# A change to a kernel

A Trainium2 kernel in raw Bass. Each change is traced through the code before it is run; then its result is given, and at the end why.

## The inputs

From the reference program:

~~~python
D_MODEL = 1024
BATCH = 1
SEQ = 512
DEPTH = 1
N_MIXERS = 2
RMS_EPS = 1e-6
DN_HEAD_DIM = 128
DN_HEADS = D_MODEL // DN_HEAD_DIM
DN_WIDTH = DN_HEADS * DN_HEAD_DIM
DN_CONV = 4
DN_CHUNK = 64
DN_IN = 4 * DN_WIDTH + 2 * DN_HEADS
SWA_HEAD_DIM = 64
SWA_HEADS = D_MODEL // SWA_HEAD_DIM
SWA_KV_HEADS = SWA_HEADS // 8
SWA_GROUP = SWA_HEADS // SWA_KV_HEADS
SWA_QKV = (SWA_HEADS + 2 * SWA_KV_HEADS) * SWA_HEAD_DIM
WINDOW = 128
SWA_BLOCK = WINDOW
NUM_BUCKETS = 32
MAX_DISTANCE = 128
D_FF = 4 * D_MODEL
N_DN_LAYERS = (DEPTH + N_MIXERS - 1) // N_MIXERS
N_SWA_LAYERS = DEPTH // N_MIXERS
NSA_HEADS = 8
NSA_KV_GROUPS = 2
NSA_HPG = NSA_HEADS // NSA_KV_GROUPS
NSA_HEAD_DIM = 64
NSA_WIDTH = NSA_HEADS * NSA_HEAD_DIM
NSA_KV_WIDTH = NSA_KV_GROUPS * NSA_HEAD_DIM
CMP_BLOCK = 32
CMP_STRIDE = 16
CMP_HIDDEN = 128
SLC_BLOCK = 64
SLC_TOPK = 16
WINDOW_2 = 512
N_BRANCH = 3
FORCED_SCORE = 1.0e4
MLA_HEADS = 8
MLA_NOPE_DIM = 64
MLA_ROPE_DIM = 32
MLA_V_DIM = 64
Q_BLOCK = 128
def setup_inputs(seed=0):
    out = dict(first_inputs(seed))
    for name, value in second_inputs(seed + 1).items():
        if name != "x":
            out[name + "_2"] = value
    return out
def setup_inputs(seed=0):
    import zlib
    import numpy as np
    out = dict(_drawn_inputs(seed))
    spreads = {}
    factors = {'norm_mix': 2.87,
     'norm_mlp': 3.322,
     'norm_final': 3.005,
     'dn_norm_w': 4.762,
     'ada_b_2': 8.0,
     'norm_g_2': 8.0,
     'cmp_pos_2': 8.0,
     'cmp_k_w1_2': 7.184,
     'cmp_k_w2_2': 6.742,
     'q_norm_g_2': 8.0,
     'w_q_up_2': 3.256,
     'kv_norm_g_2': 8.0,
     'final_norm_g_2': 2.818}
    for name, (base, spread) in spreads.items():
        noise = np.random.default_rng([zlib.crc32(name.encode()), seed]).standard_normal(out[name].shape)
        drawn = base * np.exp(spread * noise) if base else spread * noise
        out[name] = __import__('jax').numpy.asarray(drawn.astype(out[name].dtype))
    for name, factor in factors.items():
        out[name] = (out[name] * factor).astype(out[name].dtype)
    return out
~~~

## The kernel

This version passes the check below. Parts that the changes do not touch are left out, as marked.

~~~python
import itertools
from contextlib import ExitStack
import numpy as np
import concourse.bass as bass
from concourse import mybir
P = 128
D = 1024
T = 512
KT = D // P
CH = T // P
H = 8
FF = 4 * D
# ... lines 13 to 41 left out
N_NSA, N_STEPS = 64, 96
# ... lines 43 to 51 left out
def step_fill(i):
    if i < 2:
        return 6, 0
    return 4, 1 if Z_FIRST <= i < N_NSA and i % 4 else 2
def unit_hooks():
    hooks, made = {}, 0
    for i in range(Z_LAST):
        made += sum(step_fill(i))
# ... lines 60 to 68 left out
JOBS = {"rot ks": ("dve", "sin ks"), "turn vs": ("dve", "post vs"), "rot q0": ("dve", "sin q0"),
# ... lines 70 to 74 left out
        "block scores 1": ("dve", "scaled 1"), "latent sums": ("dve", "latent base"), "block turned 0": ("act", "ev block 0"),
        "block turned 1": ("act", "ev block 1"), "latent root 0": ("dve", "cq 1"), "latent root 1": ("dve", "ckv"),
# ... lines 77 to 142 left out
def build(nc, A, out, const_cols, const2_cols):
# ... lines 144 to 146 left out
    with ctx:
# ... lines 148 to 319 left out
        ps = ctx.enter_context(nc.psum_tensor("ps", [P, 8, T], F32))
# ... lines 321 to 325 left out
        for name in """ident_in const_in nm_in nm_tr nm_col ones_set ba_hi eps_set x_sq x_rms x_inv x_dg xtr xev rs_ps x_f h_hi h_lo vec_in vec_tr vec_col out_done w_hi w_lo w_used n_sq n_acc
# ... lines 327 to 334 left out
            e_sq e_add at_s at_mask at_max at_neg at_exp at_scale at_t at_tev at_lo at_o at_inv at_coef at_part at_done
# ... lines 336 to 342 left out
        STEPS = {
            "pe": ["mlp sums", "mlp across", "modulation", "positions turned", "square sums 2", "root 2 across",
                "rot ks", "turn vs", "rot q0", "turn gate", "rot kr", "rot kw", "turn vw", "square sums 1",
                "root 1 across", "rot q1", "swap k", "hidden k", "swap v", "hidden v", "rot q2", "second layer",
                "rotate kc", "rot q3", "block scores 0", "block scores 1", "latent sums", "block turned 0",
                "block turned 1", "latent root 0", "latent root 1", "block values 0", "block values 1",
# ... lines 349 to 370 left out
            "dve": ["mlp mean", "mlp inv", "mlp h 0", "mlp h 1", "mlp low 0", "mlp h 2", "mlp h 3", "mlp low 2",
# ... lines 372 to 376 left out
                "post kw", "post vw", "x base", "x normed 0", "x normed 1", "x normed 2", "sin q1", "post q1",
# ... lines 378 to 380 left out
                "sum inv", "coef", "probs", "latent base q", "latent base", "z 0", "cq 0", "cq 1", "ckv",
# ... lines 382 to 414 left out
        def after(eng, who, name):
            eng.wait_ge(s[who + "_steps"], step_count(who, name))
# ... lines 417 to 436 left out
        def step_key(i):
            if i < N_NSA:
                return "nsa", i // 16, i // 4 % 2, i // 8 % 2, i % 4
            return "mla", (i - N_NSA) // 4, None, None, i % 4
# ... lines 441 to 449 left out
        def combined(p):
            return (p + 1) // 4 if p < N_NSA // 2 else N_NSA // 8 + p - N_NSA // 2 + 1
# ... lines 452 to 496 left out
        def _(sp):
# ... lines 498 to 523 left out
            def decay_rows(use):
                if 2 <= use < H:
                    sp.wait_ge(s["clamped"], use - 1)
                elif use in (H, H + 1):
                    sp.wait_ge(s["clamped"], use - 1)
                elif use > H + 1:
# ... lines 530 to 550 left out
            for n in range(5, DN_UNITS + KT):
                if n < 8:
                    pass
                elif n < DN_UNITS:
# ... lines 555 to 614 left out
            def load_two(name):
# ... lines 616 to 622 left out
                elif name == "gk":
                    sp.dma_start(stage[:, slot, :, 0:MN], w_in2_T[:, :, AT_GATE:AT_GATE + MN]).then_inc(w_in[slot], 16)
                    sp.dma_start(stage[:, slot, :, MN:MD], w_in2_T[:, :, AT_KR:AT_KR + MR]).then_inc(w_in[slot], 16)
                elif name in ("oC", "oD"):
                    sp.dma_start(stage[:, slot, :, :].rearrange("p m c -> p (m c)"), w_out2_T[:, KH + 2 + (name == "oD"), :])\
                        .then_inc(w_in[slot], 16)
                elif name[0] == "o":
# ... lines 630 to 639 left out
            for name in UNITS2:
# ... lines 641 to 654 left out
                if name == "z6":
                    after(sp, "pe", "block turned 1")
# ... lines 657 to 672 left out
        def _(act):
# ... lines 674 to 801 left out
            def o_first(h, c):
# ... lines 803 to 805 left out
                elif h:
# ... lines 807 to 935 left out
            for m in range(KT):
                if m < KT - RING:
                    next_hi(U_MLP + (QUARTERS - 1) * 16 + KT + m, (U_MLP + m) % RING)
                elif m < KT - 1:
# ... lines 940 to 953 left out
            def taken(name):
# ... lines 955 to 959 left out
                elif name[0] == "c":
# ... lines 961 to 1019 left out
                kind, e, b, g, qt = step_key(i)
                keys, coef = (qt + 1) * P, ainv[:, i % 4:i % 4 + 1]
                act.wait_ge(s["at_inv"], i + 1)
                if kind == "nsa":
                    at = (g * 4 + e) * 3 + 1 + b
                    if i == 0:
                        after(act, "dve", "gates")
                    coef = acoef[:, i % 4:i % 4 + 1]
                    act.activation(coef, ainv[:, i % 4:i % 4 + 1], ACT.Copy, scale=gate2[:, qt, at:at + 1]).then_inc(s["at_coef"], 1)
                    act.wait_ge(s["at_coef"], i + 1)
                act.activation(prob[:, i % 2, 0:keys], prob[:, i % 2, 0:keys], ACT.Copy, scale=coef).then_inc(s["at_scale"], 1)
            def turned(i):
                act.wait_ge(s["at_t"], i + 1)
                if i >= 4:
                    act.wait_ge(s["at_o"], i // 2 - 1)
                act.activation(turned_tile(0, i), ps[:, 4, 0:(i % 4 + 1) * P], ACT.Copy).then_inc(s["at_tev"], 1)
            def block_tanh(w):
                name = f"hidden {'kv'[w]}"
                after(act, "pe", name)
                done(act.activation(hid[:, w, 0], aux_bank(name)[:, 0:2 * NCP].rearrange("p (g n) -> p g n", g=2),
                                    ACT.Tanh, scale=0.5), f"tanh {'kv'[w]}")
            def mix_high(k):
                after(act, "dve", f"mixed {k}")
                if k == 0:
                    act.wait_ge(s["w_used"], N2["z7"] + 1)
                done(act.activation(hhi[:, k], gated[:, k % 2], ACT.Copy), f"mix high {k}")
            def jobs(i):
                if i == 0:
                    value_high(1, "vw")
                if i == 2:
                    after(act, "pe", "root 1 across")
                    done(act.activation(rr1[:, :], aux_bank("root 1 across"), ACT.Copy), "ev root 1")
                if i in (12, 16):
                    block_tanh((12, 16).index(i))
                if i == 32:
                    after(act, "dve", "less max")
                    done(act.activation(csc[:, :, :], csc[:, :, :], ACT.Exp), "block exp")
                if i == 28:
                    after(act, "act", "ev cq1")
                    for w in range(2):
                        done(act.activation(csq[w][:, :], cn[:, w], ACT.Square), f"square cq{w}")
                if i == 32:
                    after(act, "act", "ev ckv")
                    done(act.activation(csq[2][:, :], cn[:, 2], ACT.Square), "square ckv")
                if i in (37, 38):
                    g = i - 37
                    after(act, "pe", f"block turned {g}")
                    done(act.activation(cpT[:, g], aux_bank(f"block turned {g}"), ACT.Copy), f"ev block {g}")
                if i in VALUE_STEP:
                    n = VALUE_STEP.index(i)
                    after(act, "pe", f"latent values {n}")
                    if n == 2:
                        after(act, "pool", "cos up 0")
                    if n == 4:
                        after(act, "dve", "mixed 3")
                    done(act.activation(v_mla[n // 4][:, n % 4, :, 0:DK], aux_bank(f"latent values {n}")[:, 0:4 * DK].rearrange("p (h d) -> p h d", h=4),
                                        ACT.Copy), f"latent values {n}")
                if i in ROPE_STEP:
                    g = ROPE_STEP.index(i)
                    after(act, "pe", f"q rope {g}")
                    if g:
                        after(act, "dve", "z 7")
                    done(act.activation(qraw[g][:, :], aux_bank(f"q rope {g}"), ACT.Copy), f"ev q rope {g}")
                for j in range(QH // 2):
                    for what, dst in enumerate((qm, km)):
                        if i == PAIR_STEP[j] + what:
                            name = f"{'qk'[what]} up {j}"
                            after(act, "pe", name)
                            if what and j < 2:
                                after(act, "pool", "key rows")
                            else:
                                act.wait_ge(s["at_s"], 32 * (j + 1) if j < 2 else N_NSA + 8 * (j - 1))
                            for r in range(2):
                                ins = act.activation(dst[group(r), 2 * j % 4 + r], aux_bank(name)[group(r)], ACT.Copy)
                            done(ins, f"ev {name}")
                if i in (70, 71):
                    for k in ((i - 70) * 2, (i - 70) * 2 + 1):
                        mix_high(k)
                if i in (76, 84, 92):
                    mix_high(4 + (76, 84, 92).index(i))
# ... lines 1100 to 1111 stand in the diff
                done(act.activation(hhi[:, KT - 1, tokens(x)], mixed(KT - 1)[:, tokens(x)], ACT.Copy), f"mix high {KT - 1} {x}")
            def squares(e, x):
                after(act, "pe", f"back {e} {x}")
                for c in (2 * x, 2 * x + 1):
                    if e:
                        after(act, "act", f"squares {e - 1} {c}")
                    done(act.activation(squared[:, c], ps[:, BACK_BANKS[e][x], c % 2 * BACK:(c % 2 + 1) * BACK],
                                        ACT.Square, accum_out=row_sums[:, c, e:e + 1]), f"squares {e} {c}")
            def out_root(x):
                after(act, "dve", f"row sums {x}")
                after(act, "act", "root table")
                done(act.activation(row_mean[:, 1, 2 * x:2 * x + 2], row_mean[:, 0, 2 * x:2 * x + 2], ACT.Sqrt,
                                    scale=1.0 / D, bias=K["eps"][:, 0:1]), f"out root {x}")
            def rows_scaled(c):
                after(act, "dve", f"out inv {c // 2}")
                done(act.activation(y[:, c, 0:D - BACK], y[:, c, 0:D - BACK], ACT.Copy, scale=row_mean[:, 2, c:c + 1]), f"y {c}")
            last_high(0)
            done(act.activation(row_mean[:, 3, 0:1], K["eps"][:, 0:1], ACT.Sqrt), "root table")
            last_high(1)
            for e in range(4):
                squares(e, 0)
            out_root(0)
            squares(0, 1)
            rows_scaled(0)
            squares(1, 1)
            rows_scaled(1)
            squares(2, 1)
            squares(3, 1)
            out_root(1)
            rows_scaled(2)
        @block.gpsimd
        def _(pool):
            def split_lo(n, slot, cols=P, ks=KT):
                pool.wait_ge(s["ba_hi"], 1) if known(n, 0) else pool.wait_ge(s["w_hi"], n)
                pool.tensor_tensor(wlo[:, slot, 0:ks, 0:cols], stage[:, slot, 0:ks, 0:cols], whi[:, slot, 0:ks, 0:cols],
                                   ALU.subtract).then_inc(s["w_lo"], 1)
            pool.memset(epsc[:, :], EPS).then_inc(s["eps_set"], 1)
            pool.memset(ones0[:, :], 1.0).then_inc(s["ones_set"], 1)
            for t in (lev32, lev64, inv, turned32, turned64):
                pool.memset(t[:, :, :], 0.0).then_inc(s["zeroed"], 1)
            pool.memset(invT[:, :, :, :], 0.0).then_inc(s["zeroed"], 1)
            pool.memset(blocks[:, :, :], 0.0).then_inc(s["zeroed"], 1)
            pool.memset(half_power[:, :], -0.5).then_inc(s["zeroed"], 1)
            pool.wait_ge(s["zeroed"], 8)
            pool.memset(blocks[:, :, :].rearrange("p r j -> p (r j)")[:, 0:BLK * BLK:BLK + 1], 1.0).then_inc(s["zeroed"], 1)
            pool.wait_ge(w_in[0], 16)
            pool.tensor_copy(whi[:, 0, :, 0:BA_N], stage[:, 0, :, 0:BA_N]).then_inc(s["ba_hi"], 1)
            split_lo(0, 0, BA_N)
            split_lo(1, 1)
            for n in range(2, 4):
                split_lo(n, n)
            def next_split(name):
                n = UNIT[name] + RING
                split_lo(n, n % RING)
            def clamp(h):
                pool.wait_ge(gcr_in[h % 2], h // 2 * 16 + 16)
                if h >= 2:
                    pool.wait_ge(s["low_ready"], h - 1)
                for c in range(CH):
                    ins = pool.tensor_scalar(dec[:, h % 2, c, :], gcrow[:, h % 2, c * P:(c + 1) * P], gcs[:, h, c:c + 1], 0.0,
                                             ALU.subtract, ALU.max)
                ins.then_inc(s["clamped"], 1)
            split_lo(RING, 0)
            for h in range(H):
                if h == 1:
                    clamp(0)
                if h:
                    clamp(h)
                next_split(f"k{h}")
            next_split("q0")
            next_split("v0")
            pool.wait_ge(s["k_norm"], 4 * H)
            pool.tensor_tensor(krs[:, :, :].rearrange("p h c -> p (h c)"), kss[:, :, :].rearrange("p h c -> p (h c)"),
                               half_power[:, :], ALU.pow).then_inc(s["k_root"], 1)
            for h in range(H - 2):
                next_split(f"z{h}")
            def out_low(h):
                pool.wait_ge(s["g_hi"], h + 1)
                pool.tensor_tensor(alo[0][:, h], gf[:, :], ahi[0][:, h], ALU.subtract).then_inc(s["g_lo"], 1)
            def out_power(h):
# ... lines 1192 to 1276 left out
            for i in range(N_STEPS):
                spine_units(i)
                if i == 1:
                    after(pool, "dve", "x base")
# ... lines 1281 to 1286 left out
                if i == 38:
                    after(pool, "dve", "latent base")
# ... lines 1289 to 1303 left out
        def _(dve):
# ... lines 1305 to 1667 left out
            for m in range(KT):
# ... lines 1669 to 1673 left out
                elif m < KT - 1:
# ... lines 1675 to 1702 left out
            after(dve, "pe", "positions turned")
# ... lines 1704 to 1811 left out
            def block_out(i, k):
                after(dve, "pe", f"block values {k}")
                dve.wait_ge(s["at_done"], combined((i - 5) // 2))
                done(dve.tensor_tensor(o_nsa[:, k, :], o_nsa[:, k, :], aux_bank(f"block values {k}"), ALU.add), f"block out {k}")
            def latent_base():
                after(dve, "pe", "latent sums")
                bank = aux_bank("latent sums")
                done(dve.tensor_scalar(lbase[:, 0:CH], bank[:, 0:CH], 4.0, EPS, ALU.mult, ALU.add), "latent base q")
                done(dve.tensor_scalar(lbase[:, CH:2 * CH], bank[:, CH:2 * CH], 8.0, EPS, ALU.mult, ALU.add), "latent base")
# ... lines 1821 to 1828 left out
            def mix(k):
                dve.wait_ge(s["at_done"], combined(N_NSA // 2 - 1 if k < 4 else N_NSA // 2 + 4 * (k - 3) - 1))
# ... lines 1831 to 1834 left out
            def out_sum(name):
# ... lines 1836 to 1840 left out
                elif name[1] != "A":
# ... lines 1842 to 1849 left out
            def most(i):
# ... lines 1851 to 1860 left out
                dve.tensor_scalar(aneg[:, c], amax[:, c], -(SCALE if i < N_NSA else SCALE_M), None, ALU.mult).then_inc(s["at_neg"], 1)
# ... lines 1862 to 1866 left out
            def turned_low(i):
                dve.wait_ge(s["at_tev"], i + 1)
                dve.tensor_tensor(turned_tile(1, i), ps[:, 4, 0:(i % 4 + 1) * P], turned_tile(0, i), ALU.subtract).then_inc(s["at_lo"], 1)
            def combine(p):
# ... lines 1871 to 1873 left out
                n, bank = combined(p), ps[:, 7, :] if kind == "nsa" else pair_cols(x)
# ... lines 1875 to 1883 left out
                dve.tensor_tensor(head_rows(p), head_rows(p), bank[DK:2 * DK], ALU.add).then_inc(s["at_done"], 1)
            def latent_low(n):
                after(dve, "act", f"latent values {n}")
                v = v_mla[n // 4][:, n % 4]
                done(dve.tensor_tensor(v[:, :, DK:2 * DK], aux_bank(f"latent values {n}")[:, 0:4 * DK].rearrange("p (h d) -> p h d", h=4),
                                       v[:, :, 0:DK], ALU.subtract), f"latent low {n}")
            def jobs(i):
                if i == 1:
                    value_low(1, "vw")
                if i - 1 in VALUE_STEP:
                    latent_low(VALUE_STEP.index(i - 1))
                if 3 <= i < 11:
                    k = i - 3
                    after(dve, "act", "ev root 1")
                    done(dve.scalar_tensor_tensor(out=xT[:, k], in0=xT[:, k], scalar=V["norm_final"][:, k:k + 1],
                                                  in1=rr1[:, :], op0=ALU.mult, op1=ALU.mult), f"x normed {k}")
                if i in (5, 17, 21):
                    q = (5, 17, 21).index(i) + 1
                    rotated(f"q{q}", q2T[:, q], ("kw", "q1", "q2")[q - 1])
                if i in (9, 10, 13, 14):
                    window((i - 9) // 4, (i - 9) % 4)
                if i in (12, 16):
                    hidden((12, 16).index(i))
                if i == 19:
                    block_keys()
                if i == 20:
                    block_keys_rotated()
                if i == 1:
                    after(dve, "pe", "square sums 1")
                    done(dve.tensor_scalar(xbase[:, 0:CH], ps[:, 4, 0:CH], 1.0, EPS, ALU.mult, ALU.add), "x base")
                if i in (27, 31):
                    block_scaled((27, 31).index(i))
                if i == 32:
                    block_less_max()
                if i == 37:
                    latent_base()
                if i == 33:
                    block_sums()
                if i == 34:
                    after(dve, "dve", "seen")
                    block_probs()
                if i in (41, 42, 43, 44):
                    block_out(i, i - 41)
                if i == 39:
                    after(dve, "pe", "latent root 0")
                    for w in range(2):
                        done(dve.scalar_tensor_tensor(out=cn[:, w], in0=cn[:, w], scalar=V["q_norm_g_2"][:, w:w + 1],
                                                      in1=aux_bank("latent root 0"), op0=ALU.mult, op1=ALU.mult), f"cq {w}")
                if i == 40:
                    after(dve, "pe", "latent root 1")
                    done(dve.scalar_tensor_tensor(out=cn[:, 2], in0=cn[:, 2], scalar=V["kv_norm_g_2"],
                                                  in1=aux_bank("latent root 1"), op0=ALU.mult, op1=ALU.mult), "ckv")
                if i in HOOKS and HOOKS[i][0] == "z":
                    z_silu(int(HOOKS[i][1]))
                if i - 2 in ROPE_STEP:
                    g = ROPE_STEP.index(i - 2)
                    after(dve, "pe", f"rot up {g}")
                    done(dve.tensor_tensor(rsin[:, :], aux_bank(f"rot up {g}"), table[:, 2], ALU.mult), f"sin up {g}")
                if i in (57, 58, 59, 65, 77, 78, 79, 82):
                    h = (57, 58, 59, 65, 77, 78, 79, 82).index(i)
                    after(dve, "dve", f"sin up {h // 4}")
                    after(dve, "pool", f"cos up {h // 4}")
                    dve.wait_ge(s["at_s"], 16 * (h + 1) if h < 4 else N_NSA + 4 * (h - 3))
                    r = group(1 - h % 2)
                    done(dve.tensor_tensor(qm[r, h % 4], rcos[r, :], rsin[r, :], ALU.add), f"q ready {h}")
                if i in (69, 70):
                    for k in range((i - 69) * 2, (i - 69) * 2 + 2):
                        mix(k)
                if i in (75, 83, 91):
                    mix(4 + (75, 83, 91).index(i))
            def last_mix(x):
                dve.wait_ge(s["at_done"], combined(N_STEPS // 2 - 2 + x))
                if x == 0:
                    after(dve, "pool", f"mix low {KT - 3}")
                done(dve.scalar_tensor_tensor(out=mixed(KT - 1)[:, tokens(x)], in0=out_tile(KT - 1)[:, tokens(x)], scalar=0.5,
                                              in1=zs2[:, KT - 1, tokens(x)], op0=ALU.mult, op1=ALU.mult), f"mixed {KT - 1} {x}")
            def last_low(x):
                after(dve, "act", f"mix high {KT - 1} {x}")
                done(dve.tensor_tensor(hlo[:, KT - 1, tokens(x)], mixed(KT - 1)[:, tokens(x)], hhi[:, KT - 1, tokens(x)], ALU.subtract),
                     f"mix low {KT - 1} {x}")
# ... lines 1964 to 1973 stand in the diff
                    out_sum(f"oB{i - A_FIRST - 17}")
                if 5 <= i and i % 2:
                    combine((i - 5) // 2)
                if i == N_STEPS:
                    for m in range(4):
                        last_sum("C", m)
                if i == N_STEPS + 1:
                    last_sum("C", 4)
                    last_sum("C", 5)
                    last_mix(0)
                    last_sum("C", 6)
                    last_sum("C", 7)
                    last_low(0)
                jobs(i)
            combine(N_STEPS // 2 - 1)
            def half_sum(m, x):
                after(dve, "pe", f"oD{m} {x}")
                after(dve, "dve", f"sum oC{m}")
                done(dve.scalar_tensor_tensor(out=xT[:, m, tokens(x)], in0=last_bank(m)[:, tokens(x)],
                                              scalar=mod[:, 2 * KT + m:2 * KT + m + 1], in1=xT[:, m, tokens(x)],
                                              op0=ALU.mult, op1=ALU.add), f"sum oD{m} {x}")
            def raw_rows(e, x):
                after(dve, "act", f"squares {e} {2 * x + 1}")
                dve.wait_ge(s["grow_in"], 16)
                done(dve.tensor_tensor(y[:, 2 * x:2 * x + 2, e * BACK:(e + 1) * BACK],
                                       ps[:, BACK_BANKS[e][x], :].rearrange("p (c f) -> p c f", c=2),
                                       bc_mid(grow[:, e * BACK:(e + 1) * BACK], 2), ALU.mult), f"raw {e} {x}")
            def row_sum(x):
                after(dve, "act", f"squares 3 {2 * x + 1}")
                done(dve.tensor_reduce(row_mean[:, 0, 2 * x:2 * x + 2], row_sums[:, 2 * x:2 * x + 2, :], AX.X, ALU.add), f"row sums {x}")
            def out_inverse(x):
                after(dve, "act", f"out root {x}")
                done(dve.reciprocal(row_mean[:, 2, 2 * x:2 * x + 2], row_mean[:, 1, 2 * x:2 * x + 2]), f"out inv {x}")
                after(dve, "dve", f"out inv {x}")
            def last_rows(c):
                done(dve.scalar_tensor_tensor(out=y[:, c, D - BACK:], in0=ps[:, BACK_BANKS[3][c // 2], c % 2 * BACK:(c % 2 + 1) * BACK],
                                              scalar=row_mean[:, 2, c:c + 1], in1=grow[:, D - BACK:], op0=ALU.mult, op1=ALU.mult),
                     f"y last {c}")
            half_sum(0, 0)
            half_sum(1, 0)
            last_mix(1)
            half_sum(2, 0)
            last_low(1)
            half_sum(3, 0)
            for m in range(4, KT):
                half_sum(m, 0)
                if m % 2 == 0:
                    raw_rows((m - 4) // 2, 0)
            half_sum(0, 1)
            raw_rows(2, 0)
            half_sum(1, 1)
            row_sum(0)
            half_sum(2, 1)
            half_sum(3, 1)
            out_inverse(0)
            last_rows(0)
            half_sum(4, 1)
            raw_rows(0, 1)
            half_sum(5, 1)
            last_rows(1)
            half_sum(6, 1)
            raw_rows(1, 1)
            half_sum(7, 1)
            raw_rows(2, 1)
            row_sum(1)
            out_inverse(1)
            last_rows(2)
            last_rows(3)
            done(dve.tensor_scalar(y[:, 3, 0:D - BACK], y[:, 3, 0:D - BACK], row_mean[:, 2, 3:4], None, ALU.mult), "y 3")
        @block.tensor
        def _(pe):
            def unit_parts(n, slot, hi, lo, width=P, ready=None, ks=range(KT), bank=None):
                pe.wait_ge(s["w_lo"], n + 1)
                bank = ps[0:width, slot % 2, :] if bank is None else bank
                todo = [(k, w, x) for k in ks for w, x in ((whi, hi), (wlo, hi), (whi, lo))]
                for i, (k, w, x) in enumerate(todo):
                    if ready is not None and i % 3 == 0:
                        ready(k)
                    mm = pe.matmul(bank, w[:, slot, k - ks[0], 0:width], x[:, k], start=(i == 0), stop=(i == len(todo) - 1))
                    if i == len(todo) - 1:
# ... lines 2054 to 2127 left out
            def consumed(n):
# ... lines 2129 to 2131 left out
                elif name[0] == "z":
# ... lines 2133 to 2193 left out
            def fill(n):
                some(stream, n)
                filled[0] += n
            def fill_to(n):
                fill(max(0, n - filled[0]))
# ... lines 2199 to 2263 left out
            def v_new(h, c):
# ... lines 2265 to 2270 left out
                elif c:
# ... lines 2272 to 2299 left out
            fill(24)
            level_32a(0)
            fill(6)
            level_32b(0)
            k_rows(0)
            fill(6)
            level_64a(0)
            fill(6)
            level_64b(0)
            fill(6)
# ... lines 2310 to 2313 left out
            for h in range(H):
# ... lines 2315 to 2317 left out
                fill(F_A)
# ... lines 2319 to 2321 left out
                fill(F_A)
# ... lines 2323 to 2326 left out
                fill(3 if ahead else F_A)
# ... lines 2328 to 2330 left out
                fill(3)
                o_first(h, 1)
                state_sum(h, 1)
                fill(F_A)
                o_rows(h, 1)
                state_read(h, 2)
                fill(F_A)
                v_new(h, 2)
                fill(3)
# ... lines 2340 to 2343 left out
                fill(F_A)
# ... lines 2345 to 2348 left out
                fill(3 if ahead else F_A)
# ... lines 2350 to 2352 left out
                fill(3)
                o_first(h, 3)
                o_rows(h, 3)
                fill(F_A)
                if ahead:
                    qk_products(g)
                    q_sums(g)
                    fill(F_A)
                    v_rows(g)
                    fill_to(48 * (g + 1))
            fill(15)
            out_turn(H - 1)
            fill(4 * 3 * (H - 1))
# ... lines 2366 to 2392 left out
            def up_units(q):
# ... lines 2394 to 2402 left out
                for m in range(first, KT):
                    if m < 2:
                        pe.wait_ge(s["res"], q * KT + KT - 1 + m)
                    elif not first or m > 2:
# ... lines 2407 to 2438 left out
            done(pe.transpose(ps[:, 4, P:P + CMP_HALF], cpos[0:CMP_HALF, :], ident[0:CMP_HALF, 0:CMP_HALF]),
                 "positions turned")
# ... lines 2441 to 2527 left out
            def block_turned(g):
                job = f"block turned {g}"
# ... lines 2530 to 2635 left out
                                   ready=(lambda k: after(pe, "pool", f"mix low {k}")) if m == 0 else None)
                for m in tiles:
                    after(pe, *UNIT_READER[UNITS2[UNITS2.index(f"oB{m}") - 2]])
                    yield from two(f"oB{m}", ks=range(KH, KH + 2),
                                   ready=(lambda k: after(pe, "pool", f"mix low {k}")) if m == 0 else None)
            def last_products(part, m):
                n, x = N2[f"o{part}"], KH + 2 + "CD".index(part)
                after(pe, "dve", f"sum o{part}{m - 2}" if m >= 2 else f"sum o{'BC'['CD'.index(part)]}{KT - 2 + m}")
                if m == 0:
                    pe.wait_ge(s["w_lo"], n + 1)
                    after(pe, "act", f"mix high {x}")
                for j, (w, h) in enumerate(((whi, hhi), (wlo, hhi), (whi, hlo))):
                    if m == 0 and j == 2:
                        after(pe, "pool" if part == "C" else "dve", f"mix low {x}")
                    mm = pe.matmul(last_bank(m), w[:, n % RING, m], h[:, x], start=(j == 0), stop=(j == 2))
                    if j == 2:
                        done(mm, f"o{part}{m}")
                    yield
            def last_fillers():
                for m in tiles:
                    yield from last_products("C", m)
            stream = itertools.chain(fillers(), out_fillers(), last_fillers())
            def fill(i, n):
                if i < Z_LAST or A_FIRST <= i:
                    some2(n)
            def jobs(i):
                if i == 0:
                    turn("vw")
                    square_sums_1()
                if i == 2:
                    job_free(pe, "root 1 across")
                    after(pe, "pool", "inv 1")
                    done(across(aux_bank("root 1 across"), nrec[:, CH:2 * CH]), "root 1 across")
                if i in (5, 17, 21):
                    rotate(f"q{(5, 17, 21).index(i) + 1}")
                if i in (9, 13):
                    swap((9, 13).index(i))
                if i in (12, 16):
                    hidden((12, 16).index(i))
                if i == 19:
                    second_layer()
                if i == 20:
                    rotate_kc()
                if 24 <= i < 32 and i % 2:
                    block_scores((i - 24) // 4, (i - 24) // 2)
                if 34 <= i < 38:
                    latent_sums(i - 34)
                if i in (37, 38):
                    block_turned(i - 37)
                if i in (39, 40):
                    latent_root(i - 39)
                if 41 <= i < 45:
                    block_values(i - 41)
                if i in VALUE_STEP:
                    latent_values(VALUE_STEP.index(i))
                if i in ROPE_STEP:
                    project_rope(ROPE_STEP.index(i))
                if i - 1 in ROPE_STEP:
                    project_rot(ROPE_STEP.index(i - 1))
                if i in PAIR_STEP:
                    project_q(PAIR_STEP.index(i))
                if i - 1 in PAIR_STEP:
                    project_k(PAIR_STEP.index(i - 1))
            def scores(i):
                kind, e, b, g, qt = step_key(i)
                if i >= 2:
                    pe.wait_ge(s["at_exp"], i - 1)
                bank = ps[:, 2 + i % 2, :]
                if kind == "nsa":
                    if qt == 0 and g == 0:
                        after(pe, "dve", f"post {('ks', 'kw')[b]}")
                        after(pe, "dve", f"post q{e}")
                    q, k = q2T[:, e, qt * P:(qt + 1) * P], kz[b][:, g, 0:(qt + 1) * P]
                else:
                    if qt == 0:
                        after(pe, "dve", f"q ready {e}")
                        after(pe, "act", f"ev k up {e // 2}")
                        pe.wait_ge(s["kr_in"], 64)
                    q, k = qm[:, e % 4, qt * P:(qt + 1) * P], km[:, e % 4, 0:(qt + 1) * P]
                pe.matmul(bank[:, 0:(qt + 1) * P], q, k, start=True, stop=True).then_inc(s["at_s"], 1)
            def turned(i):
                qt = i % 4
                pe.wait_ge(s["at_scale"], i + 1)
                if i:
                    pe.wait_ge(s["at_lo"], i)
                for c in range(qt + 1):
                    mm = pe.transpose(ps[:, 4, c * P:(c + 1) * P], prob[:, i % 2, c * P:(c + 1) * P], ident)
                mm.then_inc(s["at_t"], 1)
            def values(p):
                kind, e, b, g, x = pair_key(p)
                opens, shuts = kind == "mla" or (x, b) == (0, 0), kind == "mla" or (x, b) == (1, 1)
                n, bank = 2 * x + 1, pair_cols(x)
                pe.wait_ge(s["at_lo"], 2 * p + 2)
                if kind == "mla":
                    pe.wait_ge(s["at_done"], combined(max(p - 2, N_NSA // 2 - 1)))
                elif p >= 4 and p % 4 == 0:
                    pe.wait_ge(s["at_done"], combined(p - 1))
                if kind == "nsa" and x == 0 and g == 0 and e == 0:
                    after(pe, "dve", f"post {('vs', 'vw')[b]}")
                if p in (N_NSA // 2, N_NSA // 2 + 8):
                    after(pe, "dve", f"latent low {3 if p == N_NSA // 2 else 7}")
                for part in range(2):
                    t = turned_at(part, p)
                    both = t[:, 0:2 * n * P].rearrange("p (j c i) -> p j c i", j=2, c=n)
                    for c in range(n):
                        pe.matmul(bank.rearrange("p (j i) -> p j i", j=2), v_tile(p, c), both[:, :, c, :],
                                  start=opens and part == 0 and c == 0, stop=False)
                    mm = pe.matmul(bank[:, P:2 * P], v_tile(p, n), t[:, 2 * n * P:(2 * n + 1) * P], start=False, stop=shuts and part == 1)
                mm.then_inc(s["at_o"], 1)
# ... lines 2745 to 2756 stand in the diff
                    values(i // 2 - 2)
            def half_products(m, x):
                n, k = N2["oD"], KT - 1
                if x == 0:
                    after(pe, "dve", f"sum oD{m - 2} 0" if m >= 2 else f"sum oC{KT - 2 + m}")
                else:
                    after(pe, "dve", f"sum oD{m - 2} 1" if m >= 2 else f"sum oD{KT - 2 + m} 0")
                if m == 0:
                    pe.wait_ge(s["w_lo"], n + 1)
                    after(pe, "act", f"mix high {k} {x}")
                for j, (w, h) in enumerate(((whi, hhi), (wlo, hhi), (whi, hlo))):
                    if m == 0 and j == 2:
                        after(pe, "dve", f"mix low {k} {x}")
                    mm = pe.matmul(last_bank(m)[:, tokens(x)], w[:, n % RING, m], h[:, k, tokens(x)], start=(j == 0), stop=(j == 2))
                done(mm, f"oD{m} {x}")
            def back(m, x):
                after(pe, "dve", f"sum oD{m} {x}")
                e = m // 2
                if m == KT - 2:
                    after(pe, "dve", f"raw 0 {x}")
                for c in (2 * x, 2 * x + 1):
                    at = c % 2 * BACK + m % 2 * P
                    mm = pe.transpose(ps[:, BACK_BANKS[e][x], at:at + P], xT[:, m, c * P:(c + 1) * P], ident)
                if m % 2:
                    done(mm, f"back {e} {x}")
            half_products(0, 0)
            half_products(1, 0)
            for m in range(2, KT):
                half_products(m, 0)
                back(m - 2, 0)
            for m in tiles:
                half_products(m, 1)
                back(KT - 2 + m if m < 2 else m - 2, int(m >= 2))
            back(KT - 2, 1)
            back(KT - 1, 1)
_INS = ["x", "norm_mix", "norm_mlp", "norm_final", "dn_w_in", "dn_conv_w", "dn_a_log", "dn_dt_bias", "dn_norm_w",
        "dn_w_out", "mlp_w_up", "mlp_w_down", "c_2", "positions_2", "ada_w_2", "ada_b_2", "norm_g_2", "w_in_2",
        "cmp_pos_2", "cmp_k_w1_2", "cmp_k_w2_2", "cmp_v_w1_2", "cmp_v_w2_2", "q_norm_g_2", "w_q_up_2",
        "kv_norm_g_2", "w_kv_up_2", "w_out_2", "final_norm_g_2"]
def kernel(**inputs):
    import concourse.bacc as bacc
    from concourse.bass_utils import run_bass_kernel_spmd
    nc = bacc.Bacc("TRN2", target_bir_lowering=False, num_devices=1)
    arrays, A = {}, {}
    def give(name, a):
        arrays[name] = a
        A[name] = nc.dram_tensor(name, a.shape, mybir.dt.from_np(a.dtype), kind="ExternalInput").ap()
    for name in _INS:
        give(name, np.ascontiguousarray(inputs[name]))
    consts, cols = shape_constants()
    give("consts", consts)
    consts2, cols2 = shape_constants_2()
    give("consts2", consts2)
    out = nc.dram_tensor("out", (T, D), mybir.dt.float32, kind="ExternalOutput").ap()
    build(nc, A, out, cols, cols2)
    r = run_bass_kernel_spmd(nc, [arrays], core_ids=[0])
    return r.results[0]["out"].reshape(1, T, D)
~~~

## The check

Each version is built for the chip and then run in the instruction-level simulator with its race detector on. The run must end, and the outputs must be finite and agree with the reference within bounds. A version can fail by a data race, a semaphore race, a deadlock, NaN or inf, wrong values, a read of memory that it has not written, or a refusal by the build. The simulator fills memory that was never written with NaN and refuses most reads of bytes that still belong to an earlier tile.

## Change 1, to the kernel above

~~~diff
--- before.py
+++ after.py
@@ -1100,12 +1100,12 @@
             for i in range(N_STEPS + 2):
                 if i < N_STEPS:
                     spine_units(i)
+                if i >= 2:
+                    turned(i - 2)
                 if 1 <= i <= N_STEPS:
                     scaled(i - 1)
                 if i < N_STEPS:
                     soft(i)
-                if i >= 2:
-                    turned(i - 2)
                 jobs(i)
             def last_high(x):
                 after(act, "dve", f"mixed {KT - 1} {x}")
@@ -1964,10 +1964,10 @@
             for i in range(N_STEPS + 3):
                 if 1 <= i <= N_STEPS:
                     weigh(i - 1)
-                if i >= 3:
-                    turned_low(i - 3)
                 if i < N_STEPS:
                     most(i)
+                if 2 <= i < N_STEPS + 2:
+                    turned_low(i - 2)
                 if A_FIRST < i <= A_FIRST + 16 and (i - A_FIRST) % 2 == 0:
                     out_sum(f"oA{(i - A_FIRST) // 2 - 1}")
                 if A_FIRST + 17 <= i <= A_FIRST + 24:
@@ -2745,12 +2745,13 @@
             for i in range(N_STEPS + 3):
                 if i < N_STEPS:
                     scores(i)
-                    fill(i, step_fill(i)[0])
-                    jobs(i)
                 elif i < N_STEPS + 2:
                     fill(i, 6)
                 if 2 <= i < N_STEPS + 2:
                     turned(i - 2)
+                if i < N_STEPS:
+                    fill(i, step_fill(i)[0])
+                    jobs(i)
                 if 2 <= i < N_STEPS + 2:
                     fill(i, step_fill(i)[1] if i < N_STEPS else 6)
                 if i >= 4 and i % 2 == 0:
~~~

### Trace

1. The hunks, in the diff's order.
- ACT loop: `turned(i - 2)` moves above `scaled(i - 1)` and `soft(i)`. It reads PSUM bank 4, writes the turned tiles, waits `at_t` and `at_o`, and increments `at_tev`.
- DVE loop: `turned_low(i - 3)` before `most(i)` becomes `turned_low(i - 2)` after it. It reads bank 4, waits `at_tev` and increments `at_lo`.
- PE loop: for i < 96, `fill` and `jobs(i)` move below `turned(i - 2)`, which writes bank 4. For i = 96 and 97, `fill(i, 6)` stays above `turned`.

2. Steady state: does the tighter chain close on itself? At i = 10, PE `scores(10)` needs `at_exp` 9, from ACT trip 8. PE `turned(8)` needs `at_scale` 9 (ACT trip 9) and `at_lo` 8 (DVE `turned_low(7)`, trip 9). ACT `turned(8)` needs `at_t` 9, and `at_o` 3 from `values(2)` in PE trip 8. DVE `turned_low(8)` needs `at_tev` 9. `most(10)` precedes it and needs only `scores(10)`. `values(3)` needs `at_lo` 8. No cycle appears in these printed waits.

3. Tile reuse: does ACT overwrite a turned tile early? The wait `act.wait_ge(s["at_o"], i // 2 - 1)` moves with the write. Bank 4 between successive transposes is held by `pe.wait_ge(s["at_lo"], i)`, because the low subtraction follows the ACT copy. These close. The unprinted body of `soft` is not needed for the finding.

4. Who else uses bank 4 at the loop's start? DVE `jobs(1)` has `after(dve, "pe", "square sums 1")` and then reads `ps[:, 4, 0:CH]` for "x base". PE `jobs(0)` issues `square_sums_1()`. The first transpose, `turned(0)` in PE trip 2, writes `ps[:, 4, 0:P]`, which covers those four columns.

5. What held `turned(0)` back before? In PE trip 2 the old order ran `jobs(2)` first, with `after(pe, "pool", "inv 1")`. Pool trip 1 prints `after(pool, "dve", "x base")`, so that wait plausibly carried "x base" to PE, along with the dependence of the inverse on the base. The new order puts `turned(0)` before that wait.

6. Does another wait order it? `turned(0)` waits `at_scale` 1 and, with i = 0, skips `at_lo`. `at_scale` 1 comes from ACT `scaled(0)`, after `at_inv` 1, "gates" and `at_coef` 1. `at_inv` 1 is produced by DVE `weigh(0)` at the top of DVE trip 1. In that same trip "x base" comes after `weigh(0)`, `most(1)` and `value_low(1, "vw")`. So `at_inv` does not imply "x base". "gates" is needed by step 0 and its place in the DVE list is left out, but `scaled(0)` has always needed it. `scores(2)` needs only `at_exp` 1. The stream waits in `fill(0)` and `fill(1)` are left out; no printed one names "x base" or a later DVE step.

7. Consequence: PE may write bank 4 while DVE still has to read it. After `weigh(0)`, ACT does two activations while DVE does its maximum, its negation and a value subtraction. Nothing printed orders the two paths. The Trainium skill's PSUM page states that a TensorE write and a VectorE read of one bank and quadrant must be semaphore-guarded, and that hardware does not arbitrate. This is an unordered overlap and a bank conflict; an early write would also replace the sums used for the normalisation.

8. The tail: can PE's unmoved `fill(96, 6)` block? `last_products("C", 1)` waits "sum oB7". DVE makes it at i = A_FIRST + 24. The definition of A_FIRST is left out, but 24 ticks of C are covered exactly by four fills of 6 in trips 96 and 97, which suggests 72, hence DVE trip 96. There the new `turned_low(94)` precedes `out_sum("oB7")`. It needs ACT `turned(94)`, hence PE `turned(94)`, which stands after `fill(96, 6)`. With A_FIRST = 72 and six ticks reaching C1, this is a cycle. The old `turned_low(93)` needed only PE trip 95.

9. The last trips otherwise: `turned_low(95)` runs at DVE trip 97, `values(47)` at PE trip 98 needs `at_lo` 96, and the final `combine(47)` follows the loop. Counts agree.

10. Two faults stand. The bank 4 race at trip 2 rests on printed lines and is met first. The tail cycle at trip 96 depends on an unprinted constant and comes long after. The forecast is a data race between the first transpose and the "x base" read, with a hang as the next candidate should the race not be reported first.

Verdict before the run: it fails with a data race (chance of passing: 5 in 100).

### Result

The version failed with a data race.

~~~text
PsumBankConflict: PSUM bank conflict (core 0): DVE READ(ps) and the earlier PE WRITE(ps) both use PSUM bank 4, partitions 0-31, and nothing orders them: the earlier instruction is PE instruction #3365 and engine DVE is only synchronized with PE instructions through #3357.
Prior Instruction I-10765 :  PE Matmult wait:S[at_scale]>=1 out=[dt.float32@ps_set+2048:[[4096, 128], [1, 128]]] in=[dt.float32@const_49_set:[[1416, 128], [1, 128]], dt.float32@prob_136_set:[[1024, 128], [1, 128]]] start_tensor_calc=True stop_tensor_calc=True is_transpose=True tile_size=(128, 128) tile_position=(0, 0)  update:S[at_t]++1
Current Instruction I-5328 : DVE TensorScalarPtr wait:S[pe_steps]>=14 out=[dt.float32@xbase_149_set:[[8, 128], [1, 4]]] in=[dt.float32@ps_set+2048:[[4096, 128], [1, 4]], 1, 0.000001] op0=AluOpType.mult reverse0=False op1=AluOpType.add reverse1=False apply_transpose=False is_tensor_scalar_addr=False is_scalar_tensor_tensor=False is_tensor_tensor_scan=False negate_second_output=False  update:S[dve_steps]++1
~~~

## Trying a fix

Steps 4 to 7 found this: I-10765 is `turned(0)`, I-5328 the "x base" read, both on bank 4. PE must wait for "x base" itself, which `inv 1` no longer supplies in time. Step 8's tail cycle needs trip 96's fill below `turned(94)`.

~~~diff
--- before.py
+++ after.py
@@ -2719,4 +2719,6 @@
                 if i:
                     pe.wait_ge(s["at_lo"], i)
+                else:
+                    after(pe, "dve", "x base")
                 for c in range(qt + 1):
                     mm = pe.transpose(ps[:, 4, c * P:(c + 1) * P], prob[:, i % 2, c * P:(c + 1) * P], ident)
@@ -2746,6 +2748,4 @@
                 if i < N_STEPS:
                     scores(i)
-                elif i < N_STEPS + 2:
-                    fill(i, 6)
                 if 2 <= i < N_STEPS + 2:
                     turned(i - 2)
@@ -2753,4 +2753,6 @@
                     fill(i, step_fill(i)[0])
                     jobs(i)
+                elif i < N_STEPS + 2:
+                    fill(i, 6)
                 if 2 <= i < N_STEPS + 2:
                     fill(i, step_fill(i)[1] if i < N_STEPS else 6)
~~~

The wait puts the first transpose after the DVE read; "x base" needs only work that PE issued in trips 0 and 1, so it adds no cycle. In trips 96 and 97 the transpose now precedes the fill, so `turned_low(94)` can finish before "sum oB7" is awaited. The remaining risk is an ordering in the left-out `soft`, `weigh` or filler waits that the moved calls had supplied; the printed counts agree, so a pass is likely. Chance of passing: 83 in 100.

The patched version failed with a data race.

~~~text
PsumBankConflict: PSUM bank conflict (core 0): PE WRITE(ps) and the earlier DVE READ(ps) both use PSUM bank 7, partitions 0-31, and nothing orders them: the earlier instruction is DVE instruction #1116 and engine PE is only synchronized with DVE instructions through #1115. Two engines may not access one 2048-byte PSUM bank within the same 32-partition quadrant at the same time, reads included and whether or not their bytes overlap (here partitions 0-63 on DVE and 0-127 on PE): the bank is one single-ported RAM per partition and the hardware does not arbitrate. On trn2 the NEFF runs to completion and NRT reports TRAINIUM_NC_ERROR_TYPE_PSUM_COLLISION (NRT_EXEC_COMPLETED_WITH_ERR, code 1004), a colliding read can return corrupted data and a colliding Activation or DVE write is mostly dropped; measured for every pairing of a PE write, an Activation read or write and a DVE read or write in one block, clean across quadrants and across banks. Order the two with a semaphore wait, or put them on different banks. (neuron-cc's scheduler fences such pairs, in a pass concourse does not run; Tile 
~~~

### A second try, on top of the first

The bank 4 conflict is no longer reported; a fault it hid now shows. DVE #1116 reads bank 7, partitions 0-63; PE, synchronised through #1115, writes partitions 0-127. The message is cut, so it names no instruction. In the latent phase, `values(p)` waits for `at_lo` 2p+2 and `combined(p - 2)`. The other half of bank 7, likely its `pair_cols`, is read by `combine(p - 1)` in DVE trip 2p+3. `turned_low(2p+1)` used to follow that in trip 2p+4, so `at_lo` carried it; change 1 put it before `combine` in trip 2p+3. PE must wait for `combined(p - 1)` directly. The NSA branch already does where a new group opens, at p % 4 == 0. Moving `turned_low` back would undo the change.

~~~diff
--- before.py
+++ after.py
@@ -2730,5 +2730,5 @@
                 pe.wait_ge(s["at_lo"], 2 * p + 2)
                 if kind == "mla":
-                    pe.wait_ge(s["at_done"], combined(max(p - 2, N_NSA // 2 - 1)))
+                    pe.wait_ge(s["at_done"], combined(p - 1))
                 elif p >= 4 and p % 4 == 0:
                     pe.wait_ge(s["at_done"], combined(p - 1))
~~~

For p = 32 the count stays 8; for later p it rises by one, to the combine of the previous pair. `combine(p - 1)` needs `values(p - 1)` from PE trip 2p+2 and transposes up to trip 2p+3, all before `values(p)` in trip 2p+4, so no cycle arises; p = 47 waits for `combine(46)` in DVE trip 97. The risk left is another left-out wait that leaned on the late `turned_low`; job and filler waits that are printed name their readers. Chance of passing: 85 in 100.

The patched version passed the check.

The run confirms the two waits and the one move together; no chip ran the patched version. That DVE #1116 belongs to `combine(p - 1)` is inferred, since the message is cut and `pair_cols` is left out; the second try differs only in that one wait and passed, which bears it out. Both races are cured, with no more order than the kernel had before: the latent phase gives up starting `values(p)` beside `combine(p - 1)`. "PE must wait" is too strong: `turned_low` placed after `combine` in its trip would order them too. "Step 8's tail cycle needs" guesses at the left-out A_FIRST; no run tested that move alone.

## Why change 1 failed

The deciding rule is from the messages and the Trainium skill's PSUM page: a TensorE write and a VectorE read of one bank and quadrant need a semaphore between them, even on disjoint bytes. Before the change, `jobs(2)` ahead of `turned(0)` likely protected bank 4 through left-out Pool lines. A chip could be harmed: overlapping accesses raise `PSUM_COLLISION`, and a write to bank 4 landing first replaces the sums.

The trace in hindsight. Steps 4 to 6 decided the first race, and they hold. Step 5's "plausibly" and step 6's account of the stream waits rest on left-out lines; the result settles that nothing ordered the pair.

Step 8's A_FIRST = 72 is a guess that 24 ticks do not prove, and no run showed the hang. The patched version avoids that cycle by putting `turned` before `fill(i, 6)`.

Step 9 checked counts and missed an order: `at_lo` 2p + 2 no longer implied `combine(p - 1)`. The run of the first patch showed that race on bank 7. Step 10's "Two faults stand" is therefore wrong: it leaves out this race and counts the unproved hang.

To carry over. When a PSUM writer is hoisted past a block of jobs, list the waits in that block and check, for every trip and the first above all, that the last access to that bank by another engine is still ordered before the write. When an increment moves one trip earlier, recheck which other accesses its waiters had relied on it to imply.
